# A change to a kernel

A Trainium2 kernel in raw Bass. Each change is traced through the code before it is run; then its result is given, and at the end why.

## The inputs

From the reference program:

~~~python
D_MODEL = 1024
BATCH = 1
SEQ = 256
DEPTH = 2
N_BRANCH = 4
MIX_W = 256
SGU_GROUPS = 4
SGU_CHUNK = 128
N_Q_HEADS = 4
N_KV_HEADS = 2
HEAD_DIM = 64
WINDOW = 128
ROT_DIM = HEAD_DIM // 4
ROPE_THETA = 500000.0
SHORT_CONV = 3
CONFORMER_CONV = 31
N_GROUPS = 4
EXPERTS_PER_GROUP = 4
N_EXPERTS = N_GROUPS * EXPERTS_PER_GROUP
TOP_K = 2
D_EXPERT = 256
EPS = 1e-6
IN_WIDTHS = (MIX_W, MIX_W,
             N_Q_HEADS * HEAD_DIM, N_KV_HEADS * HEAD_DIM, N_KV_HEADS * HEAD_DIM,
             MIX_W, MIX_W, MIX_W,
             MIX_W, MIX_W)
D_IN = sum(IN_WIDTHS)
kernel_name = 'hybrid_gated_branches_hier_moe'
_drawn_inputs = setup_inputs
def setup_inputs(seed: int = 0) -> dict:
    key = jax.random.key(seed)
    ks = jax.random.split(key, 32)
    L = DEPTH
    f32 = jnp.float32
    def nrm(k, shape, scale):
        return jax.random.normal(k, shape, dtype=f32) * scale
    def gain(k, shape):
        return 1.0 + nrm(k, shape, 0.02)
    return {
        'x': nrm(ks[0], (BATCH, SEQ, D_MODEL), 1.0),
        'positions': jnp.broadcast_to(jnp.arange(SEQ, dtype=jnp.int32)[None], (BATCH, SEQ)),
        'norm1_g': gain(ks[1], (L, D_MODEL)),
        'w_in': nrm(ks[2], (L, D_MODEL, D_IN), D_MODEL ** -0.5),
        'sgu_ln_g': gain(ks[3], (L, MIX_W)),
        'sgu_ln_b': nrm(ks[4], (L, MIX_W), 0.02),
        'sgu_w': nrm(ks[5], (L, SGU_GROUPS, SGU_CHUNK, SGU_CHUNK), SGU_CHUNK ** -0.5),
        'sgu_b': gain(ks[6], (L, SGU_GROUPS, SGU_CHUNK)),
        'q_norm_g': gain(ks[7], (L, HEAD_DIM)),
        'k_norm_g': gain(ks[8], (L, HEAD_DIM)),
        'sinks': nrm(ks[9], (L, N_Q_HEADS), 0.5),
        'conv3_w': nrm(ks[10], (L, SHORT_CONV, MIX_W), SHORT_CONV ** -0.5),
        'conv31_w': nrm(ks[11], (L, CONFORMER_CONV, MIX_W), CONFORMER_CONV ** -0.5),
        'conv31_b': nrm(ks[12], (L, MIX_W), 0.02),
        'cnorm_g': gain(ks[13], (L, MIX_W)),
        'cnorm_b': nrm(ks[14], (L, MIX_W), 0.02),
        'w_branch': nrm(ks[15], (L, N_BRANCH, MIX_W, D_MODEL), MIX_W ** -0.5),
        'w_gate': nrm(ks[16], (L, D_MODEL, N_BRANCH * D_MODEL), D_MODEL ** -0.5),
        'b_gate': nrm(ks[17], (L, N_BRANCH * D_MODEL), 0.02),
        'w_o': nrm(ks[18], (L, D_MODEL, D_MODEL), D_MODEL ** -0.5),
        'norm2_g': gain(ks[19], (L, D_MODEL)),
        'w_group': nrm(ks[20], (L, D_MODEL, N_GROUPS), D_MODEL ** -0.5),
        'b_group': nrm(ks[21], (L, N_GROUPS), 0.01),
        'w_expert': nrm(ks[22], (L, D_MODEL, N_EXPERTS), D_MODEL ** -0.5),
        'b_expert': nrm(ks[23], (L, N_EXPERTS), 0.01),
        'w_e_gate': nrm(ks[24], (L, N_EXPERTS, D_MODEL, D_EXPERT), D_MODEL ** -0.5),
        'w_e_up': nrm(ks[25], (L, N_EXPERTS, D_MODEL, D_EXPERT), D_MODEL ** -0.5),
        'w_e_down': nrm(ks[26], (L, N_EXPERTS, D_EXPERT, D_MODEL), D_EXPERT ** -0.5),
    }
def setup_inputs(seed=0):
    import zlib
    import numpy as np
    out = dict(_drawn_inputs(seed))
    spreads = {}
    factors = {'sgu_ln_g': 20.708,
     'sgu_ln_b': 13.836,
     'q_norm_g': 4.017,
     'k_norm_g': 6.623,
     'sinks': 69.518,
     'cnorm_g': 12.097,
     'cnorm_b': 12.986,
     'b_gate': 3.25,
     'b_group': 90.123,
     'b_expert': 20.924,
     'sgu_b': 5.951,
     'norm2_g': 3.518}
    for name, (base, spread) in spreads.items():
        noise = np.random.default_rng([zlib.crc32(name.encode()), seed]).standard_normal(out[name].shape)
        drawn = base * np.exp(spread * noise) if base else spread * noise
        out[name] = __import__('jax').numpy.asarray(drawn.astype(out[name].dtype))
    for name, factor in factors.items():
        out[name] = (out[name] * factor).astype(out[name].dtype)
    return out
~~~

## The kernel

This version passes the check below. Parts that the changes do not touch are left out, as marked.

~~~python
from contextlib import ExitStack
import numpy as np
import concourse.bass as bass
from concourse import mybir
F32 = mybir.dt.float32
F32R = mybir.dt.float32r
I32 = mybir.dt.int32
ALU = mybir.AluOpType
ACT = mybir.ActivationFunctionType
AX = mybir.AxisListType.X
P = 128
EPS = 1e-6
ROPE_THETA = 500000.0
NEG = -1.0e30
RAW = 4
PART = 4
UNIT = 2048
DMAS = 2
def trunk(nc, x_in, positions, norm1_g, w_in, sgu_ln_g, sgu_ln_b, sgu_w, sgu_b, q_norm_g, k_norm_g, sinks,
          conv3_w, conv31_w, conv31_b, cnorm_g, cnorm_b, w_branch, w_gate, b_gate, w_o,
          norm2_g, w_group, b_group, w_expert, b_expert, w_e_gate, w_e_up, w_e_down, out):
    DEPTH, D, D_IN = w_in.shape
    SEQ = x_in.shape[1]
    T = SEQ // P
    KT = D // P
    NBR, MIX = w_branch.shape[1], w_branch.shape[2]
    CT = MIX // P
    GS = sgu_w.shape[1]
    HD = q_norm_g.shape[1]
    NQ = sinks.shape[1]
    NKV = (D_IN - 7 * MIX - NQ * HD) // (2 * HD)
    NH = NQ + NKV
    ROT = HD // 4
    HALF = ROT // 2
    K3, K31 = conv3_w.shape[1], conv31_w.shape[1]
    NG = w_group.shape[2]
    NE = w_expert.shape[2]
    EPG = NE // NG
    F = w_e_gate.shape[3]
    FT = F // P
    NR = NG + NE
# ... lines 42 to 48 left out
    NA, NM = len(units_a), len(units_m)
    assert all(n % r == 0 for n in (NA, NM) for r in (RAW, PART))
    G0, Y0, O0 = 10, 26, 30
    AHEAD = PART - 1
    def width(n, moe):
        kind, _, h = ("gu", 0, 0) if moe else units_a[n]
        return UNIT // 2 if kind == "in_last" or (kind == "out" and h == 1) else UNIT
    class At:
        def __init__(self, l, passes, moe):
            self.l, self.passes, self.moe = l, passes, moe
        def unit(self, n):
            return (self.l + 1) * NA + self.passes * NM + n if self.moe else self.l * NA + self.passes * NM + n
        def ring(self, n):
            return self.unit(n) + 1
        def slot(self, n, ring):
            return n % ring
        def landed(self, n):
            layers = self.l + 1 if self.moe else self.l
            return 16 * DMAS * (layers * (NA // RAW) + self.passes * (NM // RAW) + n // RAW + 1)
    with ExitStack() as ctx:
        def sb(name, shape, dt=F32):
            return ctx.enter_context(nc.sbuf_tensor(name, shape, dt))
        def sem(name):
            return ctx.enter_context(nc.semaphore(name))
# ... lines 73 to 101 left out
        NROW = K31 + 3 + K3
# ... lines 103 to 134 left out
        def take(n):
            at_small[0] += n
            return small[:, at_small[0] - n:at_small[0]]
        r1 = take(24 * T).rearrange("p (i t) -> p i t", t=T)
        r4 = take(12 * T * NG).rearrange("p (i t g) -> p i t g", t=T, g=NG)
        lg = take(T * NR).rearrange("p (t r) -> p t r", t=T)
        cmf = take(T * 8).rearrange("p (t m) -> p t m", t=T)
        cwf = take(NG * 16).rearrange("p (g m) -> p g m", g=NG)
        cwt = take(2 * NG * EPG).rearrange("p (q e) -> p q e", e=EPG)
        cnt = take(4 * NG).rearrange("p (i g) -> p i g", g=NG)
        pr = take(T * NE).rearrange("p (t g e) -> p t g e", t=T, g=NG)
        cmr = sb("cmr", [P, T, 16], F32R)
        tab_f = sb("tab_f", [P, 3, 8])
        tab = sb("tab", [P, 3, 8], I32)
# ... lines 149 to 180 left out
        def merged_part(h, q):
            return h[:, 4 * (q % 2):4 * (q % 2) + 4, P * (q // 2):P * (q // 2) + P]
        bank = [ctx.enter_context(nc.psum_tensor(f"bank{i}", [P, 512], F32)) for i in range(8)]
        landed = [sem(f"landed{i}") for i in range(RAW)]
        hi_done = sem("hi_done")
        split_done = sem("split_done")
# ... lines 187 to 194 left out
        def S(name):
            if name not in names:
                names[name] = sem(name)
            return names[name]
        DVE_STEPS = 157
        class Steps:
            def __init__(self, eng, s):
                self.eng, self.s, self.n = eng, s, 0
                self.base = 0
            def at(self, base):
                self.base, self.n = base, 0
            def do(self, ins):
                ins.then_inc(self.s, 1)
                self.n += 1
                self.eng.wait_ge(self.s, self.base + self.n)
            def mark(self, ins):
                ins.then_inc(self.s, 1)
                self.n += 1
                return self.n
            def upto(self, n):
                self.eng.wait_ge(self.s, self.base + n)
        block = ctx.enter_context(nc.Block())
        @block.sync
        def _(sp):
# ... lines 219 to 222 left out
            def norm_gains(l):
                sp.dma_start(g1[:, :], norm1_g[l].rearrange("(p c) -> p c", c=KT)).then_inc(par_g, 16)
# ... lines 225 to 240 left out
            def row(w, l):
                return w[l].unsqueeze(0).to_broadcast([P, w.shape[1]])
            def router_parameters(l):
                sp.dma_start(wr[:, :, 0:NG], w_group[l].rearrange("(p c) e -> p c e", c=KT)).then_inc(par_r, 16)
                sp.dma_start(wr[:, :, NG:NR], w_expert[l].rearrange("(p c) e -> p c e", c=KT)).then_inc(par_r, 16)
                sp.dma_start(rb[0:NG, :], b_group[l].unsqueeze(1)).then_inc(par_r, 16)
                sp.dma_start(rb[NG:NR, :], b_expert[l].unsqueeze(1)).then_inc(par_r, 16)
                sp.dma_start(g2[:, :], norm2_g[l].rearrange("(p c) -> p c", c=KT)).then_inc(par_r, 16)
# ... lines 249 to 285 left out
            def first_units(at, l):
                for n in range(AHEAD):
                    load(at, n, *units_a[n], l)
# ... lines 289 to 293 left out
            with sp.Fori(0, DEPTH) as l:
                before = sp.value_load(tab[0:1, 0, 7:8], min_val=0, max_val=DEPTH * (NG + 1))
                at = At(l, before, False)
                for n in range(AHEAD, NA):
                    load(at, n, *units_a[n], l)
                with sp.Fori(0, NG - 1) as g:
                    at = At(l, before + g, True)
                    for n, (kind, i, h) in enumerate(units_m):
                        load(at, n, kind, i, h, l, g * EPG + i, table=n == NM - 1)
                npass = sp.value_load(tab[0:1, 0, 6:7], min_val=NG, max_val=NG + 1)
                with sp.Fori(NG - 1, npass) as p:
                    g = sp.value_load(tab[0:1, 0, bass.ds(p, 1)], min_val=0, max_val=NG - 1)
                    at = At(l, before + p, True)
                    for n, (kind, i, h) in enumerate(units_m):
                        load(at, n, kind, i, h, l, g * EPG + i)
                nxt = (l + 1) % DEPTH
                first_units(At(l + 1, before + npass, False), nxt)
                sp.wait_ge(S("x_mid"), 4 * (l + 1))
                norm_gains(nxt)
                mixer_parameters(nxt)
                sp.wait_ge(S("gp_hi"), 2 * (before + l) + 2)
                router_parameters(nxt)
            for t in range(T):
# ... lines 317 to 325 left out
            def step(ins):
                ins.then_inc(pool_consts, 1)
                k[0] += 1
                pool.wait_ge(pool_consts, k[0])
# ... lines 330 to 367 left out
            def power(ready, dst, src, width, done, l):
                pool.wait_ge(S(ready), l + 1)
                g.tensor_tensor(dst, src, mhalf[:, 0:width], ALU.pow).then_inc(S(done), 1)
# ... lines 371 to 386 left out
        def _(act):
            a = nc.scalar
            def hi(at, n):
                slot = at.slot(n, RAW)
                act.wait_ge(landed[slot], at.landed(n))
                act.wait_ge(unit_used, at.ring(n))
                w = width(n, at.moe)
                a.activation(w_hi[:, at.slot(n, PART), 0:w], raw[:, slot, 0:w], ACT.Copy).then_inc(hi_done, 1)
            def used(at, n):
                act.wait_ge(unit_used, at.unit(n) + PART + 1)
            def pass_tokens(half, slot):
                a.activation(g_hi[:, 4 * half:4 * half + 4, :], xg[:, 4 * half:4 * half + 4, bass.ds(slot, P)],
                             ACT.Copy).then_inc(S("gp_hi"), 1)
            def scale_rows(l, n, t):
                act.wait_ge(S(n + "_rs"), l + 1)
                a.activation(xn[:, t, :, :], x[:, t, :].rearrange("q (p c) -> q c p", c=KT), ACT.Identity,
                             scale=rstd[:, t:t + 1]).then_inc(S(n + "_xa"), 1)
            act.wait_ge(S("angles"), 1)
            a.activation(cos_sin[:, :, :, :], rope[:, 0, 0:2, 0:2, :], ACT.Sin).then_inc(S("rope_ready"), 1)
            def square(t):
                a.activation(xn[:, t, :, :].rearrange("p k s -> p (k s)"), x[:, t, :], ACT.Square,
                             accum_out=ssq[:, t:t + 1]).then_inc(S("n1_ssq"), 1)
# ... lines 409 to 416 left out
            with act.Fori(0, DEPTH) as l:
                before = act.value_load(tab[0:1, 0, 7:8], min_val=0, max_val=DEPTH * (NG + 1))
                at = At(l, before, False)
                act.wait_ge(par_g, 16 * (l + 1))
                for k in range(KT):
# ... lines 422 to 424 left out
                act.wait_ge(par_a, 16 * 14 * (l + 1))
                a.activation(bg_hi[:, :], bg_raw[:, :], ACT.Copy).then_inc(S("bg_hi_done"), 1)
                for n in range(AHEAD, 6):
                    hi(at, n)
# ... lines 429 to 437 left out
                for t in range(T):
                    a.activation(qkv[:, t, :], bank[2 + t][:, :], ACT.Copy).then_inc(S("win_act"), 1)
                hi(at, 8)
                hi(at, 9)
                hi(at, 10)
                used(at, 5)
                a.activation(c_b[:, :, :].rearrange("p c s -> p (c s)"), bank[0][:, :], ACT.Copy).then_inc(S("win_act"), 1)
                a.activation(c_gate[:, :, :].rearrange("p c s -> p (c s)"), bank[1][:, :],
                             ACT.Copy).then_inc(S("win_act"), 1)
                hi(at, 11)
                hi(at, 12)
# ... lines 449 to 452 left out
                def gate(b):
                    used(at, G0 + 2 * b + 1)
                    for t in range(T):
                        if b == 6 and t == 0:
                            act.wait_ge(S("o_done"), l + 1)
                        a.activation(gates[:, b, t, :], bank[(2 * b + t + 1) % 4][:, :],
                                     ACT.Sigmoid).then_inc(S("gates_done"), 1)
                hi(at, 14)
                for t in range(T):
                    act.wait_ge(S("qk_tp"), T * l + t + 1)
                    a.activation(qk_t[:, t, :], bank[6 + t][:, 0:384], ACT.Copy).then_inc(S("qk_t_done"), 1)
                hi(at, 15)
                gate(0)
# ... lines 466 to 481 left out
                for i, b in enumerate((7, 4, 5)):
                    act.wait_ge(S("p_tp"), 3 * l + i + 1)
                    a.activation(p_t[:, 4 * i:4 * i + 4, :].rearrange("p a s -> p (a s)"), bank[b][:, :],
                                 ACT.Copy).then_inc(S("p_t_done"), 1)
                hi(at, 22)
                act.wait_ge(S("ya_done"), l + 1)
                a.activation(y_hi[:, 0, :], u_t[:, :], ACT.Copy).then_inc(S("y_hi_done"), 1)
                act.wait_ge(S("yc_done"), l + 1)
                a.activation(y_hi[:, 2, :], yc_out, ACT.Copy).then_inc(S("y_hi_done"), 1)
                hi(at, 23)
                gate(4)
                act.wait_ge(S("o_done"), l + 1)
                a.activation(y_hi[:, 1, :], bank[6][:, :], ACT.Copy).then_inc(S("y_hi_done"), 1)
                hi(at, 24)
                hi(at, 25)
                gate(5)
                hi(at, 26)
                act.wait_ge(S("dc_done"), l + 1)
                a.activation(d_sig[:, :, :].rearrange("p c s -> p (c s)"), d_acc[:, :, :].rearrange("p c s -> p (c s)"),
                             ACT.Square).then_inc(S("dsq_done"), 1)
                hi(at, 27)
                gate(6)
                hi(at, 28)
                gate(7)
                hi(at, 29)
                act.wait_ge(S("dv_done"), l + 1)
                a.activation(dn[1], dn[0], ACT.Ln).then_inc(S("dln_done"), 1)
                act.wait_ge(S("dln_done"), l + 1)
                a.activation(dn[1], dn[1], ACT.Exp, scale=-0.5).then_inc(S("dr0_done"), 1)
                act.wait_ge(S("dx_done"), l + 1)
                for c in range(CT):
                    a.activation(d_sig[:, c, :], d_acc[:, c, :], ACT.Silu, bias=cols[:, c, K31 + 2:K31 + 3],
                                 scale=cols[:, c, K31 + 1:K31 + 2]).then_inc(S("yd_done"), 1)
                act.wait_ge(S("yd_done"), CT * (l + 1))
                a.activation(y_hi[:, 3, :], d_sig[:, :, :].rearrange("p c s -> p (c s)"), ACT.Copy).then_inc(S("y_hi_done"), 1)
                for n in range(30, 33):
                    hi(at, n)
                for q in range(4):
                    act.wait_ge(S("m_tp"), 4 * l + q + 1)
                    a.activation(merged_part(h_hi, q), bank[q][:, :].rearrange("p (k s) -> p k s", k=4),
                                 ACT.Copy).then_inc(S("m_hi_done"), 1)
                for n in range(33, NA):
                    hi(at, n)
                at = At(l, before, True)
                hi(at, 0)
                hi(at, 1)
                for t in range(T):
                    act.wait_ge(S("x_mid"), 4 * l + 2 * t + 2)
                    a.activation(xn[:, t, :, :].rearrange("p k s -> p (k s)"), x[:, t, :], ACT.Square,
                                 accum_out=ssq[:, t:t + 1]).then_inc(S("n2_ssq"), 1)
                scale_rows(l, "n2", 0)
                act.wait_ge(par_r, 16 * 5 * (l + 1))
                for k in (0, 1, 4, 5):
                    act.wait_ge(S("n2_t"), 4 * l + k // 2 + 1)
                    a.activation(h32[:, k, :], bank[4 + k // 2][:, 256 * (k % 2):256 * (k % 2) + 256], ACT.Identity,
                                 scale=g2[:, k:k + 1]).then_inc(S("h32_act"), 1)
                for t in range(T):
                    if t == 0:
                        act.wait_ge(S("n2_xa"), l + 1)
                    else:
                        act.wait_ge(S("n2_xd"), l + 1)
                    a.activation(xt_hi[:, t, :, :], xn[:, t, :, :], ACT.Copy).then_inc(S("xt_hi_done"), 1)
                hi(at, 2)
                act.wait_ge(S("gd_done"), l + 1)
                a.activation(r4[:, 2, :, :].rearrange("p t g -> p (t g)"), r4[:, 1, :, :].rearrange("p t g -> p (t g)"),
                             ACT.Exp).then_inc(S("ge_done"), 1)
                for k in range(KT):
                    act.wait_ge(S("g_tp"), KT * l + k + 1)
                    a.activation(xg[:, k, :], bank[4 + k % 4][:, :], ACT.Identity,
                                 scale=g2[:, k:k + 1]).then_inc(S("g_act"), 1)
                    if k == 3:
                        act.wait_ge(S("dm_done"), l + 1)
                        a.activation(r1[:, 8, :], r1[:, 7, :], ACT.Exp).then_inc(S("x2_done"), 1)
                    if k == 5:
                        act.wait_ge(S("g_act"), KT * l + 4)
                        pass_tokens(0, 0)
                act.wait_ge(S("cmf_done"), l + 1)
                a.activation(cmr[:, :, 0:8], cmf[:, :, :], ACT.Copy).then_inc(S("cm_hi_done"), 1)
                act.wait_ge(S("tab_ready"), l + 1)
                act.wait_ge(S("g_act"), KT * (l + 1))
                pass_tokens(1, 0)
                npass = act.value_load(tab[0:1, 0, 6:7], min_val=NG, max_val=NG + 1)
                with act.Fori(0, npass) as p:
                    tile = act.value_load(tab[0:1, 1, bass.ds(p + 1, 1)], min_val=0, max_val=NG - 1)
                    PP = before + p
                    at = At(l, PP, True)
                    def silu(e):
                        act.wait_ge(unit_used, at.unit((1, 3, 6, 9)[e]) + PART + 1)
                        a.activation(sil[:, e % 2, :], bank[6 + e % 2][:, 0:F], ACT.Silu).then_inc(S("sil_done"), 1)
                    def hidden(e):
                        act.wait_ge(S("hid_tp"), EPG * PP + e + 1)
                        a.activation(hd_hi[:, e % 2, :, :].rearrange("p f s -> p (f s)"), bank[6 + e % 2][:, 0:F],
                                     ACT.Copy).then_inc(S("hd_hi_done"), 1)
                    a.activation(warm[:, 0:1], ones[0:1, 0:1], ACT.Silu)
                    hi(at, 3)
                    hi(at, 4)
                    silu(0)
                    hi(at, 5)
                    hidden(0)
                    hi(at, 6)
                    silu(1)
                    hi(at, 7)
                    hi(at, 8)
                    hidden(1)
                    hi(at, 9)
                    silu(2)
                    hi(at, 10)
                    hi(at, 11)
                    hidden(2)
                    silu(3)
                    pass_tokens(0, tile * P)
                    pass_tokens(1, tile * P)
                    ahead = At(l, PP + 1, True)
                    hi(ahead, 0)
                    hidden(3)
                    hi(ahead, 1)
                    for h in range(2):
                        if h == 0:
                            act.wait_ge(S("y_bank"), PP + 1)
                        else:
                            used(at, 11)
                        a.activation(z_hi[:, 512 * h:512 * h + 512], bank[4 + h][:, :], ACT.Copy).then_inc(S("z_hi_done"), 1)
                    hi(ahead, 2)
                for t in range(T):
                    act.wait_ge(S("x_out"), 2 * T * l + 2 * t + 2)
                    square(t)
                scale_rows(l + 1, "n1", 0)
        @block.vector
        def _(dve):
            v = nc.vector
            step = Steps(dve, dve_step)
            def lo(at, n):
                slot, part = at.slot(n, RAW), at.slot(n, PART)
                dve.wait_ge(hi_done, at.unit(n) + 1)
                w = width(n, at.moe)
                v.tensor_tensor(w_lo[:, part, 0:w], raw[:, slot, 0:w], w_hi[:, part, 0:w].bitcast(F32),
                                ALU.subtract).then_inc(split_done, 1)
            def pass_low(passes, half, slot):
                dve.wait_ge(S("gp_hi"), 2 * passes + half + 1)
                k = slice(4 * half, 4 * half + 4)
                v.tensor_tensor(g_lo[:, k, :], xg[:, k, bass.ds(slot, P)], g_hi[:, k, :].bitcast(F32),
                                ALU.subtract).then_inc(S("gp_lo"), 1)
            def bc(ap, shape, axis):
                return ap.unsqueeze(axis).to_broadcast(shape)
            v.memset(dpad[:, :, 0:K31 - 1], 0.0).then_inc(split_done, RAW)
            v.memset(bx[:, 0, 0:K3 - 1], 0.0).then_inc(unit_used, PART)
            v.memset(bx[:, 1, 0:K3 - 1], 0.0)
# ... lines 629 to 656 left out
            def rstd_input(l, n):
                dve.wait_ge(S(n + "_ssq"), T * (l + 1))
                v.tensor_scalar(ssq[:, :], ssq[:, :], 1.0 / D, EPS, ALU.mult, ALU.add).then_inc(S(n + "_ms"), 1)
            def scale_rows(l, n, t):
                dve.wait_ge(S(n + "_rs"), l + 1)
                v.tensor_scalar(xn[:, t, :, :], x[:, t, :].rearrange("q (p c) -> q c p", c=KT), rstd[:, t:t + 1], None,
                                ALU.mult).then_inc(S(n + "_xd"), 1)
# ... lines 664 to 671 left out
            with dve.Fori(0, DEPTH) as l:
                before = dve.value_load(tab[0:1, 0, 7:8], min_val=0, max_val=DEPTH * (NG + 1))
                step.at(n_first + DVE_STEPS * l)
                at = At(l, before, False)
                for k in range(KT):
                    dve.wait_ge(S("h_hi_done"), KT * l + 2 * (k // 2) + 2)
# ... lines 678 to 840 left out
                def conformer_low():
                    dve.wait_ge(S("y_hi_done"), 4 * (l + 1))
                    v.tensor_tensor(y_lo[:, 3, :], d_sig[:, :, :].rearrange("p c s -> p (c s)"),
                                    y_hi[:, 3, :].bitcast(F32), ALU.subtract).then_inc(S("y_lo_done"), 1)
                def merged_low(q):
                    dve.wait_ge(S("m_hi_done"), 4 * l + q + 1)
                    v.tensor_tensor(merged_part(h_lo, q), bank[q][:, :].rearrange("p (k s) -> p k s", k=4),
                                    merged_part(h_hi, q).bitcast(F32), ALU.subtract).then_inc(S("m_lo_done"), 1)
                def merge(n):
                    dve.wait_ge(S("gates_done"), 16 * l + 4 * n + 4)
                    def add(i):
                        t, h = i // 2, i % 2
                        dst = merged[:, t, 512 * h:512 * h + 512]
                        dve.wait_ge(S("y_evac"), 16 * l + 4 * n + i + 1)
                        if n > 1:
                            dve.wait_ge(S("m_add"), 12 * l + 4 * (n - 2) + i + 1)
                        v.tensor_tensor(dst, dst, gates[:, 2 * n + h, t, :], ALU.add).then_inc(S("m_add"), 1)
# ... lines 858 to 883 left out
                for n in range(32, NA):
                    lo(at, n)
                at_m = At(l, before, True)
                lo(at_m, 0)
                for i in range(4):
# ... lines 889 to 901 left out
                    v.tensor_scalar(h32[:, k, :], bank[4 + k // 2][:, 256 * (k % 2):256 * (k % 2) + 256], g2[:, k:k + 1], None,
                                    ALU.mult).then_inc(S("h32_dve"), 1)
                for t in range(T):
                    dve.wait_ge(S("xt_hi_done"), T * l + t + 1)
                    v.tensor_tensor(xt_lo[:, t, :, :], xn[:, t, :, :], xt_hi[:, t, :, :].bitcast(F32),
                                    ALU.subtract).then_inc(S("xt_lo_done"), 1)
                lo(at, 2)
                dve.wait_ge(S("lt_done"), l + 1)
                v.tensor_scalar(lt[:, :], bank[0][0:NR, 0:SEQ], rb[:, 0:1], None, ALU.add).then_inc(S("lt_sb"), 1)
                dve.wait_ge(S("lg_tp"), l + 1)
                step.do(v.tensor_copy(lg[:, :, :], bank[1][:, 0:T * NR].rearrange("p (t r) -> p t r", t=T)))
                gl = lg[:, :, 0:NG]
                el = lg[:, :, NG:NR].rearrange("p t (g e) -> p t g e", g=NG)
                b4 = lambda ap: bc(ap, [P, T, NG], 2)
                wi = lambda i: bc(widx[:, i, :], [P, T, NG], 1)
                def first_max(dst, val, m, i):
                    step.do(v.tensor_reduce(m, val, AX, ALU.max))
                    step.do(v.tensor_tensor(dst, val, b4(m), ALU.is_equal))
                    step.do(v.tensor_tensor(dst, dst, wi(0), ALU.mult))
                    step.do(v.tensor_reduce(r1[:, i, :], dst, AX, ALU.max))
                    step.do(v.tensor_tensor(dst, dst, b4(r1[:, i, :]), ALU.is_equal))
                goh, gm = r4[:, 0], r1[:, 0]
                first_max(goh, gl, gm, 1)
                v.tensor_copy(r4[:, 3], goh).then_inc(S("goh_done"), 1)
                v.tensor_tensor(r4[:, 1], gl, b4(gm), ALU.subtract).then_inc(S("gd_done"), 1)
                for i, w in ((12, 1), (13, 2)):
                    step.do(v.tensor_tensor(r4[:, 8], goh, wi(w), ALU.mult))
                    step.do(v.tensor_reduce(r1[:, i, :], r4[:, 8], AX, ALU.add))
                dve.wait_ge(S("rank_done"), l + 1)
                step.do(v.tensor_tensor(r4[:, 8], bank[2][:, 0:T * NG].rearrange("p (t g) -> p t g", t=T), goh, ALU.mult))
                step.do(v.tensor_reduce(r1[:, 11, :], r4[:, 8], AX, ALU.add))
                step.do(v.tensor_copy(cnt[:, 0, :], bank[2][:, T * NG:T * NG + NG]))
                rk, ov = r1[:, 11, :], r1[:, 14, :]
                step.do(v.tensor_scalar(ov, rk, float(P), None, ALU.is_ge))
                step.do(v.scalar_tensor_tensor(out=r1[:, 15, :], in0=r1[:, 12, :], scalar=float(P), in1=rk,
                                               op0=ALU.mult, op1=ALU.add))
                step.do(v.scalar_tensor_tensor(out=r1[:, 16, :], in0=r1[:, 13, :], scalar=float(P), in1=rk,
                                               op0=ALU.mult, op1=ALU.subtract))
                step.do(v.scalar_tensor_tensor(out=r1[:, 16, :], in0=r1[:, 16, :], scalar=float(2 * P - 1),
                                               in1=r1[:, 15, :], op0=ALU.add, op1=ALU.subtract))
                step.do(v.tensor_tensor(r1[:, 16, :], r1[:, 16, :], ov, ALU.mult))
                pos = r1[:, 17, :]
                step.do(v.tensor_tensor(pos, r1[:, 15, :], r1[:, 16, :], ALU.add))
                for t in range(T):
                    v.tensor_scalar(sel[:, t, :], iota[:, :], r1[:, 17, t:t + 1], None, ALU.is_equal).then_inc(S("sel_done"), 1)
                for t in range(T):
                    v.tensor_scalar(diag[:, t, :], ident[:, :], r1[:, 17, t:t + 1], None, ALU.mult).then_inc(S("diag_done"), 1)
                step.do(v.tensor_tensor(pr, el, bc(goh, [P, T, NG, EPG], 3), ALU.mult))
                ein, oh1, e2, oh2 = r4[:, 4], r4[:, 5], r4[:, 6], r4[:, 7]
                step.do(v.tensor_reduce(ein, pr.rearrange("p t g e -> p t e g"), AX, ALU.add))
                first_max(oh1, ein, r1[:, 3], 4)
                step.do(v.scalar_tensor_tensor(out=e2, in0=oh1, scalar=NEG, in1=ein, op0=ALU.mult, op1=ALU.add))
                first_max(oh2, e2, r1[:, 5], 6)
                v.tensor_tensor(r1[:, 7, :], r1[:, 5, :], r1[:, 3, :], ALU.subtract).then_inc(S("dm_done"), 1)
                dve.wait_ge(S("ge_done"), l + 1)
                step.do(v.tensor_reduce(r1[:, 9, :], r4[:, 2], AX, ALU.add))
                step.do(v.reciprocal(r1[:, 10, :], r1[:, 9, :]))
                step.do(v.tensor_scalar(cnt[:, 1, :], cnt[:, 0, :], float(P), None, ALU.is_gt))
                step.do(v.tensor_tensor(cnt[:, 2, :], cnt[:, 1, :], widx[:, 1, :], ALU.mult))
                step.do(v.tensor_tensor(cnt[:, 3, :], cnt[:, 1, :], widx[:, 2, :], ALU.mult))
                step.do(v.tensor_reduce(tab_f[:, 0, NG:NG + 1], cnt[:, 2, :], AX, ALU.add))
                step.do(v.tensor_reduce(tab_f[:, 1, NG:NG + 1], cnt[:, 3, :], AX, ALU.add))
                step.do(v.tensor_scalar(tab_f[:, 2, NG:NG + 1], tab_f[:, 1, NG:NG + 1], float(NG), None, ALU.add))
                step.do(v.tensor_reduce(tab_f[:, 0, 6:7], cnt[:, 1, :], AX, ALU.add))
                step.do(v.tensor_scalar(tab_f[:, 0, 6:7], tab_f[:, 0, 6:7], float(NG), None, ALU.add))
                step.do(v.tensor_tensor(tab_f[:, 0, 7:8], tab_f[:, 0, 7:8], tab_f[:, 0, 6:7], ALU.add))
                v.tensor_copy(tab[:, :, :], tab_f[:, :, :]).then_inc(S("tab_ready"), 1)
                dve.wait_ge(S("posb_done"), l + 1)
                v.tensor_copy(posb[:, :], bank[3][:, 0:SEQ]).then_inc(S("posb_read"), 1)
                pass_low(before + l, 0, 0)
                dve.wait_ge(S("x2_done"), l + 1)
                step.do(v.tensor_scalar(r1[:, 18, :], r1[:, 8, :], 1.0, None, ALU.add))
                step.do(v.reciprocal(r1[:, 19, :], r1[:, 18, :]))
                step.do(v.tensor_tensor(r1[:, 20, :], r1[:, 19, :], r1[:, 8, :], ALU.mult))
                step.do(v.tensor_tensor(r1[:, 19, :], r1[:, 19, :], r1[:, 10, :], ALU.mult))
                step.do(v.tensor_tensor(r1[:, 20, :], r1[:, 20, :], r1[:, 10, :], ALU.mult))
                step.do(v.tensor_tensor(r4[:, 9], oh1, b4(r1[:, 19, :]), ALU.mult))
                step.do(v.tensor_tensor(r4[:, 10], oh2, b4(r1[:, 20, :]), ALU.mult))
                step.do(v.tensor_tensor(r4[:, 9], r4[:, 9], r4[:, 10], ALU.add))
                step.do(v.tensor_tensor(cmf[:, :, 4:8], r4[:, 9], b4(ov), ALU.mult))
                v.tensor_tensor(cmf[:, :, 0:4], r4[:, 9], cmf[:, :, 4:8], ALU.subtract).then_inc(S("cmf_done"), 1)
                dve.wait_ge(S("cm_hi_done"), l + 1)
                v.tensor_tensor(cmr[:, :, 8:16], cmf[:, :, :], cmr[:, :, 0:8].bitcast(F32), ALU.subtract).then_inc(S("cm_lo_done"), 1)
                dve.wait_ge(S("cw_done"), l + 1)
                step.do(v.tensor_copy(cwf[:, :, :], bank[4][:, 0:NG * 16].rearrange("p (g n) -> p g n", g=NG)))
                v.tensor_tensor(cwt[:, :, :].rearrange("p (m g) e -> p g m e", m=2),
                                cwf[:, :, 0:8].rearrange("p g (m e) -> p g m e", m=2),
                                cwf[:, :, 8:16].rearrange("p g (m e) -> p g m e", m=2), ALU.add).then_inc(S("cw_read"), 1)
                assert step.n == DVE_STEPS, ("dve steps of a layer", step.n)
                dve.wait_ge(S("cw_read"), l + 1)
                dve.wait_ge(S("tab_ready"), l + 1)
                pass_low(before + l, 1, 0)
                v.memset(sel_t.bitcast(F32), 0.0).then_inc(S("selt_done"), 1)
                npass = dve.value_load(tab[0:1, 0, 6:7], min_val=NG, max_val=NG + 1)
                with dve.Fori(0, npass) as p:
                    tile = dve.value_load(tab[0:1, 1, bass.ds(p, 1)], min_val=0, max_val=NG - 1)
                    tile_next = dve.value_load(tab[0:1, 1, bass.ds(p + 1, 1)], min_val=0, max_val=NG - 1)
                    cw = dve.value_load(tab[0:1, 2, bass.ds(p, 1)], min_val=0, max_val=2 * NG - 1)
                    PP = before + p
                    at = At(l, PP, True)
                    cwf2 = cwt.rearrange("p q e -> p (q e)")
                    def hidden(e):
                        dve.wait_ge(S("sil_done"), EPG * PP + e + 1)
                        v.scalar_tensor_tensor(out=hid[:, e % 2, :], in0=sil[:, e % 2, :],
                                               scalar=cwf2[:, bass.ds(cw * EPG + e, 1)], in1=bank[6 + e % 2][:, F:2 * F],
                                               op0=ALU.mult, op1=ALU.mult).then_inc(S("hid_done"), 1)
                    def hidden_lo(e):
                        dve.wait_ge(S("hd_hi_done"), EPG * PP + e + 1)
                        v.tensor_tensor(hd_lo[:, e % 2, :, :].rearrange("p f s -> p (f s)"), bank[6 + e % 2][:, 0:F],
                                        hd_hi[:, e % 2, :, :].rearrange("p f s -> p (f s)").bitcast(F32),
                                        ALU.subtract).then_inc(S("hd_lo_done"), 1)
                    lo(at, 3)
                    hidden(0)
                    lo(at, 4)
                    hidden_lo(0)
                    lo(at, 5)
                    hidden(1)
                    lo(at, 6)
                    lo(at, 7)
                    hidden_lo(1)
                    lo(at, 8)
                    hidden(2)
                    lo(at, 9)
                    lo(at, 10)
                    hidden_lo(2)
                    lo(at, 11)
                    hidden(3)
                    pass_low(PP + l + 1, 0, tile_next * P)
                    pass_low(PP + l + 1, 1, tile_next * P)
                    hidden_lo(3)
                    ahead = At(l, PP + 1, True)
                    lo(ahead, 0)
                    lo(ahead, 1)
                    dve.wait_ge(S("scattered"), PP + l + 1)
                    v.tensor_scalar(sel_t, posb[:, :], icol[:, bass.ds(tile, 1)], None, ALU.is_equal)
                    for h in range(2):
                        dve.wait_ge(S("z_hi_done"), 2 * PP + h + 1)
                        last = v.tensor_tensor(z_lo[:, 512 * h:512 * h + 512], bank[4 + h][:, :],
                                               z_hi[:, 512 * h:512 * h + 512].bitcast(F32), ALU.subtract)
                    last.then_inc(S("selt_done"), 1)
                    lo(ahead, 2)
                dve.wait_ge(S("scattered"), before + npass + l + 1)
                for i in range(4):
                    xs = x[:, i // 2, 512 * (i % 2):512 * (i % 2) + 512]
                    v.tensor_tensor(xs, bank[i][:, :], xs, ALU.add).then_inc(S("x_out"), 1)
                rstd_input(l + 1, "n1")
                scale_rows(l + 1, "n1", 1)
        @block.tensor
        def _(pe):
            mm = nc.tensor.matmul
            tp = nc.tensor.transpose
            def ready(at, n):
                pe.wait_ge(split_done, at.unit(n) + RAW + 1)
            def three(ps, a2, b2, first, last, shared=False):
                mm(ps, a2[0], b2[0], start=first, stop=False, skip_group_check=shared)
                mm(ps, a2[1], b2[0], start=False, stop=False, skip_group_check=shared)
                return mm(ps, a2[0], b2[1], start=False, stop=last, skip_group_check=shared)
            def parts(at, n, shape, **kw):
                s = at.slot(n, PART)
                return [w[:, s, :].rearrange(shape, **kw) for w in (w_hi, w_lo)]
            def both(pair, *ix):
                return [w[(slice(None),) + ix] for w in pair]
            H = [h_hi, h_lo]
            pe.wait_ge(pool_consts, 25)
            pe.wait_ge(S("tab_zero"), 1)
            with pe.Fori(0, DEPTH) as l:
                before = pe.value_load(tab[0:1, 0, 7:8], min_val=0, max_val=DEPTH * (NG + 1))
                at = At(l, before, False)
                pe.wait_ge(S("n1_xa"), l + 1)
                pe.wait_ge(S("n1_xd"), l + 1)
# ... lines 1072 to 1085 left out
                def tokens(job, b2, k, t, first, last, col=0, n=512, shared=False):
                    return three(bank[job][:, col:col + n], both(H, k, slice(P * t, P * t + P)), b2, first, last, shared)
                def channels(job, wp, k, kk, f, first, last):
                    fb = f % 2
                    return three(bank[job][:, 256 * fb:256 * fb + 256], both(wp, kk, slice(P * f, P * f + P)),
                                 both(H, k), first and fb == 0, last, True)
# ... lines 1092 to 1156 left out
                def score(ps, h, tq, tk):
                    r = slice(HD * (h // 2), HD * (h // 2) + HD)
                    return mm(ps, qk_t[r, tq, P * (h % 2):P * (h % 2) + P], qk_t[r, tk, 2 * P:3 * P], start=True, stop=True)
# ... lines 1160 to 1217 left out
                Y = [y_hi, y_lo]
# ... lines 1219 to 1238 left out
                def merged_tp(t):
                    for k in range(KT):
                        if k % 4 == 0:
                            pe.wait_ge(S("m_add"), 12 * l + 8 + 2 * t + k // 4 + 1)
                        last = tp(bank[2 * t + k // 4][:, P * (k % 4):P * (k % 4) + P], merged[:, t, P * k:P * k + P],
                                  ident[:, :])
                        if k % 4 == 3:
                            last.then_inc(S("m_tp"), 1)
                def project(n, t):
                    _, k0, tiles = units_a[n]
                    pe.wait_ge(S("m_lo_done"), 4 * l + 2 * t + k0 // 4 + 1)
                    ready(at, n)
                    wp = parts(at, n, "p (c m) -> p c m", c=2)
                    for c in range(tiles):
                        k = k0 + c
                        for h in range(2):
                            last = three(bank[4 + 2 * t + h][:, :], both(H, k, slice(P * t, P * t + P)),
                                         both(wp, c, slice(512 * h, 512 * h + 512)), k == 0, k == KT - 1)
                    if t == T - 1:
                        last.then_inc(unit_used, 1)
                    elif n == NA - 1:
                        last.then_inc(S("o_half"), 1)
                merged_tp(0)
                project(O0, 0)
                merged_tp(1)
                project(O0 + 1, 0)
                project(O0, 1)
                project(O0 + 1, 1)
                for n in range(O0 + 2, NA - 2):
                    project(n, 0)
                    project(n, 1)
                project(NA - 2, 0)
                project(NA - 1, 0)
                project(NA - 2, 1)
                project(NA - 1, 1)
                pe.wait_ge(S("n2_xa"), l + 1)
                pe.wait_ge(S("n2_xd"), l + 1)
                for k in range(KT):
                    for t in range(T):
                        c = 256 * (k % 2) + P * t
                        last = tp(bank[4 + k // 2][:, c:c + P], xn[:, t, k, :], ident[:, :])
                    if k % 2:
                        last.then_inc(S("n2_t"), 1)
                pe.wait_ge(par_r, 16 * 5 * (l + 1))
                pe.wait_ge(S("h32_act"), 4 * (l + 1))
                pe.wait_ge(S("h32_dve"), 4 * (l + 1))
                for k in range(KT):
                    last = mm(bank[0][0:NR, 0:SEQ], wr[:, k, :], h32[:, k, :], start=k == 0, stop=k == KT - 1)
                last.then_inc(S("lt_done"), 1)
                pe.wait_ge(S("lt_sb"), l + 1)
                for t in range(T):
                    last = mm(bank[1][:, NR * t:NR * t + NR], lt[:, P * t:P * t + P], ident[0:NR, 0:NR], start=True, stop=True)
                last.then_inc(S("lg_tp"), 1)
                pe.wait_ge(S("goh_done"), l + 1)
                mm(bank[2][:, 0:NG], below[:, :], r4[:, 3, 0, :], start=True, stop=True)
                mm(bank[2][:, NG:2 * NG], below[:, :], r4[:, 3, 1, :], start=True, stop=False)
                mm(bank[2][:, NG:2 * NG], ones[:, :], r4[:, 3, 0, :], start=False, stop=True)
                mm(bank[2][:, 2 * NG:3 * NG], ones[:, :], r4[:, 3, 0, :], start=True, stop=False)
                mm(bank[2][:, 2 * NG:3 * NG], ones[:, :], r4[:, 3, 1, :], start=False, stop=True).then_inc(S("rank_done"), 1)
                pe.wait_ge(S("sel_done"), T * (l + 1))
                pe.wait_ge(S("xt_lo_done"), T * (l + 1))
                for k in range(KT):
                    if k >= 4:
                        pe.wait_ge(S("g_act"), KT * l + k - 4 + 1)
                    for i in range(2 * T):
                        last = mm(bank[4 + k % 4][:, :], (xt_hi, xt_lo)[i % 2][:, i // 2, k, :], sel[:, i // 2, :],
                                  start=i == 0, stop=i == 2 * T - 1)
                    last.then_inc(S("g_tp"), 1)
                    if k == 3:
                        pe.wait_ge(S("diag_done"), T * (l + 1))
                        mm(bank[3][:, 0:SEQ], ones[:, :], diag[:, :, :].rearrange("p t s -> p (t s)"), start=True,
                           stop=True).then_inc(S("posb_done"), 1)
                for i in range(4):
                    if i == 3:
                        pe.wait_ge(S("posb_read"), l + 1)
                    mm(bank[i][:, :], bsel[0:4, 4, :], bsel[0:4, 0:4, :].rearrange("p b s -> p (b s)"), start=True, stop=False,
                       skip_group_check=True)
                pe.wait_ge(S("g_act"), KT * (l + 1))
                pe.wait_ge(S("tab_ready"), l + 1)
                pe.wait_ge(S("cm_lo_done"), l + 1)
                for g in range(NG):
                    for t in range(T):
                        last = mm(bank[4][:, 16 * g:16 * g + 16], sel[:, t, P * g:P * g + P], cmr[:, t, :],
                                  start=t == 0, stop=t == T - 1)
                last.then_inc(S("cw_done"), 1)
                def scatter():
                    for i in range(4):
                        t, h = i // 2, i % 2
                        for zz in (z_hi, z_lo):
                            last = mm(bank[i][:, :], sel_t[:, P * t:P * t + P], zz[:, 512 * h:512 * h + 512],
                                      start=False, stop=zz is z_lo, skip_group_check=True)
                    last.then_inc(S("scattered"), 1)
                npass = pe.value_load(tab[0:1, 0, 6:7], min_val=NG, max_val=NG + 1)
                with pe.Fori(0, npass) as p:
                    PP = before + p
                    at = At(l, PP, True)
                    G = [g_hi, g_lo]
                    HD_ = [hd_hi, hd_lo]
                    def gate_up(e, h, n):
                        if e == 0:
                            pe.wait_ge(S("gp_lo"), 2 * (PP + l) + h + 1)
                        ready(at, n)
                        wp = parts(at, n, "p (w c f) -> p w c f", w=2, c=4)
                        for c in range(4):
                            k = 4 * h + c
                            last = three(bank[6 + e % 2][:, :].rearrange("p (w f) -> p w f", w=2), both(G, k),
                                         [w[:, :, c, :] for w in wp], k == 0, k == KT - 1)
                        last.then_inc(unit_used, 1)
                    def hidden_tp(e):
                        pe.wait_ge(S("hid_done"), EPG * PP + e + 1)
                        for f in range(FT):
                            last = tp(bank[6 + e % 2][:, P * f:P * f + P], hid[:, e % 2, P * f:P * f + P], ident[:, :])
                        last.then_inc(S("hid_tp"), 1)
                    def down(e, n):
                        ready(at, n)
                        pe.wait_ge(S("hd_lo_done"), EPG * PP + e + 1)
                        wp = parts(at, n, "p (c m) -> p c m", c=FT)
                        for h in range(2):
                            if e == EPG - 1 and h == 1:
                                last.then_inc(S("y_bank"), 1)
                            for f in range(FT):
                                last = three(bank[4 + h][:, :], both(HD_, e % 2, f), both(wp, f, slice(512 * h, 512 * h + 512)),
                                             e == 0 and f == 0, e == EPG - 1 and f == FT - 1)
                        last.then_inc(unit_used, 1)
                    gate_up(0, 0, 0)
                    gate_up(0, 1, 1)
                    gate_up(1, 0, 2)
                    hidden_tp(0)
                    gate_up(1, 1, 3)
                    pe.wait_ge(S("selt_done"), PP + l + 1)
                    down(0, 4)
                    gate_up(2, 0, 5)
                    hidden_tp(1)
                    gate_up(2, 1, 6)
                    down(1, 7)
                    gate_up(3, 0, 8)
                    hidden_tp(2)
                    gate_up(3, 1, 9)
                    down(2, 10)
                    hidden_tp(3)
                    scatter()
                    down(3, 11)
                pe.wait_ge(S("selt_done"), before + npass + l + 1)
                scatter()
_INS = ['x', 'positions', 'norm1_g', 'w_in', 'sgu_ln_g', 'sgu_ln_b', 'sgu_w', 'sgu_b', 'q_norm_g', 'k_norm_g', 'sinks',
        'conv3_w', 'conv31_w', 'conv31_b', 'cnorm_g', 'cnorm_b', 'w_branch', 'w_gate', 'b_gate', 'w_o',
        'norm2_g', 'w_group', 'b_group', 'w_expert', 'b_expert', 'w_e_gate', 'w_e_up', 'w_e_down']
def kernel(**inputs):
# ... lines 1387 to 1390 left out
    for name in _INS:
        a = np.ascontiguousarray(inputs[name])
        arrays[f"in_{name}"] = a
        args.append(nc.dram_tensor(f"in_{name}", a.shape, mybir.dt.from_np(a.dtype), kind="ExternalInput").ap())
    args.append(nc.dram_tensor("out_x", inputs["x"].shape, F32, kind="ExternalOutput").ap())
# ... lines 1396 to 1399 left out
~~~

## The check

Each version is built for the chip and then run in the instruction-level simulator with its race detector on. The run must end, and the outputs must be finite and agree with the reference within bounds. A version can fail by a data race, a semaphore race, a deadlock, NaN or inf, wrong values, a read of memory that it has not written, or a refusal by the build. The simulator fills memory that was never written with NaN and refuses most reads of bytes that still belong to an earlier tile. The race detector takes semaphore waits and drains, with what follows from them, as order. Queue order serves between TensorE's matmuls and transposes, except in the row-tile case below; on another engine it does not order a compute instruction's write after an earlier compute instruction's read, whatever the distance. It also counts as data races, when nothing orders them, two engines on one PSUM bank and 32-partition quadrant, reads included; two matmuls from different row tiles of one tiling mode into one bank and quadrant; and two Pool instructions in which different Q7 cores both read or both write the same 16 partitions, the cores being counted from each operand's start partition. A wait on an engine's compute instruction covers its earlier compute instructions. Most reads of SBUF or PSUM bytes last written under another tensor's name are refused, padding included.

## Change 1, to the kernel above

~~~diff
--- before.py
+++ after.py
@@ -555,8 +555,6 @@
                     if k == 5:
                         act.wait_ge(S("g_act"), KT * l + 4)
                         pass_tokens(0, 0)
-                act.wait_ge(S("cmf_done"), l + 1)
-                a.activation(cmr[:, :, 0:8], cmf[:, :, :], ACT.Copy).then_inc(S("cm_hi_done"), 1)
                 act.wait_ge(S("tab_ready"), l + 1)
                 act.wait_ge(S("g_act"), KT * (l + 1))
                 pass_tokens(1, 0)
@@ -968,7 +966,6 @@
                 v.tensor_copy(tab[:, :, :], tab_f[:, :, :]).then_inc(S("tab_ready"), 1)
                 dve.wait_ge(S("posb_done"), l + 1)
                 v.tensor_copy(posb[:, :], bank[3][:, 0:SEQ]).then_inc(S("posb_read"), 1)
-                pass_low(before + l, 0, 0)
                 dve.wait_ge(S("x2_done"), l + 1)
                 step.do(v.tensor_scalar(r1[:, 18, :], r1[:, 8, :], 1.0, None, ALU.add))
                 step.do(v.reciprocal(r1[:, 19, :], r1[:, 18, :]))
@@ -980,6 +977,8 @@
                 step.do(v.tensor_tensor(r4[:, 9], r4[:, 9], r4[:, 10], ALU.add))
                 step.do(v.tensor_tensor(cmf[:, :, 4:8], r4[:, 9], b4(ov), ALU.mult))
                 v.tensor_tensor(cmf[:, :, 0:4], r4[:, 9], cmf[:, :, 4:8], ALU.subtract).then_inc(S("cmf_done"), 1)
+                dve.wait_ge(S("cmf_done"), l + 1)
+                v.tensor_copy(cmr[:, :, 0:8], cmf[:, :, :]).then_inc(S("cm_hi_done"), 1)
                 dve.wait_ge(S("cm_hi_done"), l + 1)
                 v.tensor_tensor(cmr[:, :, 8:16], cmf[:, :, :], cmr[:, :, 0:8].bitcast(F32), ALU.subtract).then_inc(S("cm_lo_done"), 1)
                 dve.wait_ge(S("cw_done"), l + 1)
@@ -990,6 +989,7 @@
                 assert step.n == DVE_STEPS, ("dve steps of a layer", step.n)
                 dve.wait_ge(S("cw_read"), l + 1)
                 dve.wait_ge(S("tab_ready"), l + 1)
+                pass_low(before + l, 0, 0)
                 pass_low(before + l, 1, 0)
                 v.memset(sel_t.bitcast(F32), 0.0).then_inc(S("selt_done"), 1)
                 npass = dve.value_load(tab[0:1, 0, 6:7], min_val=NG, max_val=NG + 1)
~~~

### Trace

1. Hunks in order.
   - ACT, after the `g_act` loop: the wait on `cmf_done` and the Copy `cmf` -> `cmr[:, :, 0:8]` with its `cm_hi_done` increment go.
   - DVE, after `posb_read`: `pass_low(before + l, 0, 0)` goes (reads `xg`, `g_hi`; writes `g_lo[0:4]`; increments `gp_lo`).
   - DVE, after the `cmf_done` increment: a wait on `cmf_done` and `v.tensor_copy(cmr[:, :, 0:8], cmf[:, :, :])` with `cm_hi_done` appear.
   - DVE, after the `cw_read` and `tab_ready` waits: `pass_low(before + l, 0, 0)` appears before half 1.

2. Is the new copy legal? Both operands are SBUF, shaped [128, T=2, 8]; `cmf` is F32, `cmr` F32R. DVE already writes F32R into `cmr[:, :, 8:16]` and `w_lo`. No PSUM is involved, and GpSimd is not the engine. If the F32R rounding differed from ACT's, the low half is computed from the stored `cmr[:, :, 0:8].bitcast(F32)`, so hi plus lo would still track `cmf`. Exact rounding of this copy is something the Trainium skill does not say; at worst the combine weights would lose low bits in the matmul. No visible refusal or large error follows.

3. Does the copy read finished data? `cmf[:, :, 4:8]` is a `step.do`, so its completion is waited. `cmf[:, :, 0:4]` increments `cmf_done`; the new wait is `cmf_done >= l + 1`: 1 in layer 0, 2 in layer 1, with one increment a layer. The following subtract waits `cm_hi_done >= l + 1`, now met by DVE's copy. The same-engine read-after-write warning is answered at both links by semaphores.

4. Can the copy overwrite `cmr` while PE still reads it from layer 0? PE's reads end in `cw_done`, and DVE waits `cw_done >= 1` later in layer 0, before any layer 1 write. PE in turn waits `cm_lo_done`, an increment on the subtract after the copy. Reuse of `cmf` in layer 1 is behind that same chain, since `cw_done` follows `cm_lo_done`. Ordered both ways.

5. Which order did ACT lose with `cmf_done`? It now goes from k=7 to `tab_ready`, `g_act >= 8*(l+1)` and `pass_tokens(1, 0)`. This writes `g_hi[4:8]`, possibly before DVE finishes `cmf`. DVE work in that interval touches `posb`, `r1`, `r4`, `cmf`, not `g_hi`; the allocation lines are left out. PE reads `g_hi` only past `gp_lo`. Next `hi(at, 3)` writes `w_hi` under its own `unit_used` wait. `silu(0)` requires PE to finish unit 1, after PE's `cm_lo_done` wait, so `sil`, `hd_hi`, `z_hi` writes remain later than `cmf`. Rewriting `r1[:, 8]` in layer 1 is behind the `x_out` waits.

6. Does SP's parameter reload depend on the lost wait? `gp_hi >= 2*(before+l)+2` is reached by `pass_tokens(1, 0)`, behind `tab_ready` and all eight `g_act`. DVE's uses of `rb` and `g2` precede `tab_ready`; PE's use of `wr` precedes `lt_done`. ACT's last `g2` read is in `g_act`. The reload stays safe.

7. Does the delayed `pass_low` form a cycle? Layer 0, before=0: it needs `gp_hi >= 1`, half 1 needs 2; ACT supplies both with no wait on `cmf_done`. DVE meanwhile waits `cw_done`, where PE needs `g_act = 8`, `tab_ready`, `cm_lo_done`, none depending on `gp_lo`. PE's first `gp_lo` wait is in `gate_up(0, 0, 0)`, after `cw_done` is issued. With four passes, layer 1 has before=4: waits 11 and 12 on `gp_hi`. Layer 0 produced 2 + 2*4 = 10, so these are the next two increments. A middle pass, p=2, waits 2*3+1 = 7 and 8; unaffected. No cycle.

8. Could `g_hi[0:4]` be replaced before delayed half 0 reads it? The next writer is `pass_tokens(0, tile * P)` after `silu(3)`, which needs unit 9; unit 0 needed `gp_lo >= 1`, from this very subtract. Thus the overwrite waits for the read. `g_lo[0:4]` from the previous layer had its PE readers behind the `scattered` wait. `xg` is rewritten only next layer.

9. Do counts move? Neither moved nor new instruction uses `step.do`, so `step.n == 157` holds. `gp_lo` still receives half 0 before half 1; `cm_hi_done` has one increment a layer, from one engine. No mixed increments arise.

10. No fault is found. The riskiest new access is DVE's write of `cmr[:, :, 0:8]`, closed by `cw_done` against the old reader and `cm_lo_done` for the new one. Left-out aliasing of `g_hi` and F32R rounding are the residual doubts. The forecast is a pass.

Verdict before the run: it passes the check (chance of passing: 93 in 100).

### Result

The version passed the check.

## Why change 1 passed

A near version failed with a data race:

~~~text
PsumBankConflict: PSUM bank conflict (core 0): PE WRITE(bank6) and the earlier Activation READ(bank6) both use PSUM bank 6, partitions 0-31, and nothing orders them: the earlier instruction is Activation instruction #122 and engine PE is only synchronized with Activation instructions through #121.
Prior Instruction I-1505 : ACT Activation wait:S[g_tp]>=R[Activation_tmp_1502] out=[dt.float32@gates_set+3072:[[8192, 128], [1, 512]]] in=[dt.float32@bank6_set:[[512, 128], [1, 512]], 0, dt.float32@g2_set+6:[[8, 128], [1, 1]], 0] func=ActivationFunctionType.Identity  update:S[g_act]++1
[cut]
~~~

From that version to this one:

~~~diff
--- before.py
+++ after.py
@@ -1314,5 +1314,5 @@
                     mm(bank[i][:, :], bsel[0:4, 4, :], bsel[0:4, 0:4, :].rearrange("p b s -> p (b s)"), start=True, stop=False,
                        skip_group_check=True)
-                pe.wait_ge(S("g_act"), KT * l + 5)
+                pe.wait_ge(S("g_act"), KT * (l + 1))
                 pe.wait_ge(S("tab_ready"), l + 1)
                 pe.wait_ge(S("cm_lo_done"), l + 1)
~~~

Moving the `cmr` high copy from ACT to DVE removes an indirect order. Before, ACT issued that copy after all eight `xg` activations, and a wait on an engine's compute instruction covers its earlier compute ones (the check's rule). So PE's `cm_lo_done` wait, through `cm_hi_done`, also covered ACT's reads of banks 4 to 7. Now `cm_hi_done` comes from DVE, and DVE's `x2_done` wait reaches back only to the Exp at k == 3.

`pe.wait_ge(S("g_act"), KT * (l + 1))` keeps the order directly: 8 in layer 0, 16 in layer 1. It stands before the `bank[4]` combine matmuls and before `gate_up(0, 0, 0)`, which writes `bank[6]`.

The near version waited for `KT * l + 5`, covering k = 0 to 4. The message names ACT's read of bank6 with `g2_set+6`, thus k = 6, as Activation #122. The `gp_lo` wait for half 0 reaches ACT only through `pass_tokens(0, 0)`, issued after k = 5 and likely #121. The PE write is likely `gate_up(0, 0, 0)`. The deciding rule, from the check and the message, is that two engines on one PSUM bank and quadrant need an order. The Trainium skill's PSUM page agrees and reports a collision error with wrong data on chip.

The trace in hindsight. The trace reached a pass without closing the risk that mattered. Step 5 asked what order was lost with `cmf_done`, but tested only ACT's own later writes, not that `cm_lo_done` ceased to cover ACT's reads of banks 4 to 7. Step 7 quotes "`g_act = 8`" only to exclude a cycle; it is the line that prevents the bank conflict. Step 10 names the write of `cmr[:, :, 0:8]` as riskiest, a different place. Steps 3, 4, 7, 8 and 9 hold when recounted: in step 7, `gp_hi` waits 11 and 12 follow 10 increments. Step 2 left F32R rounding open and steps 5 and 10 the left-out allocations; the pass settles both for the simulator, and the chip was not run.

To carry over. When an instruction moves from one engine to another, list which earlier reads of its old engine were covered through its semaphore, and find the wait, direct or through another engine, that still orders each later writer of those PSUM banks.
